# A change to a kernel

A Trainium2 kernel in raw Bass. Each change is traced through the code before it is run; then its result is given, and at the end why.

## The inputs

From the reference program:

~~~python
D_MODEL = 1024
BATCH = 1
SEQ = 256
DEPTH = 1
DEC_BATCH = 8
DEC_SEQ = 8
PAST_LEN = 2048
PAGE_SIZE = 128
SSD_D_INNER = D_MODEL
SSD_HEADDIM = 64
SSD_HEADS = SSD_D_INNER // SSD_HEADDIM
SSD_GROUPS = 2
SSD_STATE = 128
SSD_CONV = 4
SSD_CHUNK = 128
SSD_CONV_DIM = SSD_D_INNER + 2 * SSD_GROUPS * SSD_STATE
S5_WIDTH = D_MODEL
S5_GROUP = 16
S5_GROUPS = S5_WIDTH // S5_GROUP
S5_STATE = 64
IN_PROJ_SPLITS = (
    SSD_D_INNER,
    SSD_D_INNER + SSD_CONV_DIM,
    SSD_D_INNER + SSD_CONV_DIM + SSD_HEADS,
    SSD_D_INNER + SSD_CONV_DIM + SSD_HEADS + S5_WIDTH,
    SSD_D_INNER + SSD_CONV_DIM + SSD_HEADS + S5_WIDTH + D_MODEL,
)
IN_PROJ_DIM = SSD_D_INNER + SSD_CONV_DIM + SSD_HEADS + S5_WIDTH + 2 * D_MODEL
MEM_LEN = 256
MEM_HEADS = 4
MEM_HEAD_DIM = D_MODEL // MEM_HEADS
MOE_GROUPS = 4
MOE_EXPERTS_PER_GROUP = 8
MOE_TOP_K = 2
MOE_D_FF = D_MODEL // 2
NORM_EPS = 1e-6
kernel_name = 'hybrid_ssd_s5_memxattn_hmoe_step'
~~~

The reference program's inputs, by name, type and shape:

~~~text
x_prompt: float32 [1, 256, 1024]
x_sample: float32 [8, 8, 1024]
state_conv: float32 [1, 8, 3, 1536]
state_ssd: float32 [1, 8, 16, 64, 128]
state_s5_re: float32 [1, 8, 64, 64]
state_s5_im: float32 [1, 8, 64, 64]
cache_mem_k: float32 [1, 8, 256, 4, 256]
cache_mem_v: float32 [1, 8, 256, 4, 256]
mem_prompt: float32 [1, 256, 1024]
norm_mix_g: float32 [1, 1024]
w_in: float32 [1, 1024, 5648]
conv_w: float32 [1, 4, 1536]
conv_b: float32 [1, 1536]
ssd_dt_bias: float32 [1, 16]
ssd_a_log: float32 [1, 16]
ssd_d: float32 [1, 16]
ssd_norm_g: float32 [1, 1024]
w_ssd_branch: float32 [1, 1024, 1024]
s5_lambda_re: float32 [1, 64, 64]
s5_lambda_im: float32 [1, 64, 64]
s5_log_step: float32 [1, 64]
s5_b_re: float32 [1, 64, 64, 16]
s5_b_im: float32 [1, 64, 64, 16]
s5_c_re: float32 [1, 64, 16, 64]
s5_c_im: float32 [1, 64, 16, 64]
s5_d: float32 [1, 1024]
w_glu: float32 [1, 1024, 2048]
b_glu: float32 [1, 2048]
w_mix_out: float32 [1, 1024, 1024]
norm_mem_q_g: float32 [1, 1024]
norm_mem_kv_g: float32 [1, 1024]
w_mem_q: float32 [1, 1024, 1024]
w_mem_k: float32 [1, 1024, 1024]
w_mem_v: float32 [1, 1024, 1024]
w_mem_o: float32 [1, 1024, 1024]
norm_ffn_g: float32 [1, 1024]
w_router_group: float32 [1, 1024, 4]
b_router_group: float32 [1, 4]
w_router_expert: float32 [1, 1024, 32]
b_router_expert: float32 [1, 32]
w_exp_gate: float32 [1, 4, 8, 1024, 512]
w_exp_up: float32 [1, 4, 8, 1024, 512]
w_exp_down: float32 [1, 4, 8, 512, 1024]
norm_final_g: float32 [1024]
~~~

## The kernel

This version passes the check below. Parts that the changes do not touch are left out, as marked.

~~~python
from contextlib import ExitStack
import concourse.bass as bass
from concourse import mybir
F32 = mybir.dt.float32
F32R = mybir.dt.float32r
I32 = mybir.dt.int32
ACT = mybir.ActivationFunctionType
ALU = mybir.AluOpType
AX = mybir.AxisListType
P = 128
D = 1024
KT = D // P
NP, NS = 256, 64
T = NP + NS
NB, LS = 8, 8
ROWS = (128, 128, 64)
# ... lines 17 to 29 left out
CH = 2048
RAW = 6
PAIR = 4
CHUNKS = [(x, part, half) for x, part in ((0, 0), (0, 1), (1, 0), (1, 1), (0, 2), (1, 2)) for half in range(2)]
NCH = len(CHUNKS)
GCH = NCH * NE // 2
AHEAD = PAIR
CD0, LO0 = 8, RAW
RING = 6
STAT_SLOTS = 3
COL = {"z": 0, "xbc": D, "dt": D + CD, "u5": D + CD + HEADS, "ga": D + CD + HEADS + D, "gb": D + CD + HEADS + 2 * D}
V_MIX, V_SSD, V_Q, V_KV, V_FFN, V_D5, V_GLU, V_CW, V_CB = 0, 8, 16, 24, 32, 40, 48, 64, 112
BLOCKS = (
    [(f"u5{i}", "w_in", COL["u5"] + BLK * i) for i in range(2)]
    + [(f"xbc{i}", "w_in", COL["xbc"] + BLK * i) for i in range(3)]
# ... lines 45 to 50 stand in the diff
    + [("gv0", "w_glu", 0), ("gg0", "w_glu", D), ("gv1", "w_glu", BLK), ("gg1", "w_glu", D + BLK)]
    + [(f"mx{i}", "w_mix_out", BLK * i) for i in range(2)]
    + [(f"q{i}", "w_mem_q", BLK * i) for i in range(2)]
# ... lines 54 to 60 stand in the diff
    _kind, _i = _name[:-1], int(_name[-1])
    UNIT_LAST += [f"{_kind}{2 * _i + _h}2" if _kind in ("mx", "o") else f"{_kind}{4 * _i + 2 * _h + 1}" for _h in range(2)]
FILL = (
    [("xbc", m) for m in range(CT)]
    + [("mk", m) for m in range(KT)]
# ... lines 66 to 71 stand in the diff
    j += [f"u5{m}" for m in range(KT)]
    j += ["s5h", "cvs"]
    j += [f"bt{q}" for q in range(4)] + [f"ct{q}" for q in range(4)]
    j += [f"m{c}{h}" for c in range(2) for h in range(2)]
    for st in range(NST):
        j += [f"bu{st}r", f"bu{st}i"]
# ... lines 78 to 87 stand in the diff
        if q < 3:
            j += [f"csb{q + 1}{c}" for c in range(NC)]
        for t in (2 * q, 2 * q + 1):
# ... lines 91 to 100 stand in the diff
    j += [f"hq{c}{h}" for c in range(NC) for h in range(2)]
    j += [f"q{m}" for m in range(KT)]
    j += ["sc00", "sc01"]
    for k in range(2 * MH):
        j.append("pt%d%d" % divmod(k, MH))
        if k + 2 < 2 * MH:
            j.append("sc%d%d" % divmod(k + 2, MH))
        j.append("ao%d%d" % divmod(k, MH))
    j += [f"kt0{i}" for i in range(4)]
    for b in range(NB):
        if b < NB - 1:
            j += [f"kt{b + 1}{i}" for i in range(4)]
        if b:
            j.append(f"ot{b - 1}")
        j.append(f"sp{b}")
    j.append(f"ot{NB - 1}")
    j += [f"o{u}{c}" for u in range(4) for c in range(NC)]
    j += [f"ft{c}{h}" for c in range(NC) for h in range(2)]
    j += ["lg", "rk"]
    return j
PLAN = plan()
# ... lines 122 to 134 stand in the diff
).split()
def layer(nc, a, o):
    ctx = ExitStack()
    with ctx:
        def sb(name, shape, dt=F32):
            return ctx.enter_context(nc.sbuf_tensor(name, shape, dt))
        def sem(name):
            return ctx.enter_context(nc.semaphore(name))
        ring_at = (nc.sbuf_base + 31) // 32 * 32
        ring = sb("ring", [P, RING * 4096])
        work_at = (nc.sbuf_base + 31) // 32 * 32
        work = sb("work", [P, 23820])
        def rounded(name, at, cols):
            return nc.alloc_sbuf_tensor_at(name, [P, cols], F32R, offset=at)
        usplit = rounded("usplit", ring_at + 4 * STAT_SLOTS * 4096, 4 * CH)
# ... lines 150 to 153 left out
        slots = [ring[:, 4096 * i:4096 * (i + 1)] for i in range(RING)]
        def w(at, *dims):
            n = 1
            for d in dims:
                n *= d
            v = work[:, at:at + n]
            return view(v, dims)
        def r(at, *dims):
# ... lines 162 to 164 left out
            at += STAT_SLOTS * 4096
            return view(ring[:, at:at + n], dims)
        def view(v, dims):
            names = "abcd"[:len(dims)]
            if len(dims) == 1:
                return v
            kw = {names[i]: dims[i] for i in range(len(dims) - 1)}
            return v.rearrange(f"p ({' '.join(names)}) -> p {' '.join(names)}", **kw)
        ident = sb("ident", [P, P])
        ones = sb("ones", [P, P])
        upto = sb("upto", [P, P])
        before = sb("before", [P, P])
# ... lines 177 to 204 left out
        np_i = sb("np_i", [P, 1], I32)
        cg = sb("cg", [P, NG * NE])
        psum = [ctx.enter_context(nc.psum_tensor(f"bank{i}", [P, 512], F32)) for i in range(8)]
        s = {n: sem(n) for n in SEMS}
        full = [sem(f"full{i}") for i in range(RB)]
        free = [sem(f"free{i}") for i in range(RB)]
        w_in_sem = [sem(f"w_slot{i}") for i in range(STAT_SLOTS)]
        raw_in = [sem(f"raw_in{i}") for i in range(RAW)]
        def bank(job):
            return psum[BANK[job][0]]
        def got(eng, job):
            b, turn = BANK[job]
            eng.wait_ge(full[b], turn + 1)
        def done(eng, job):
            b, turn = BANK[job]
            eng.wait_ge(free[b], turn + 1)
        def emptied(ins, job):
            ins.then_inc(free[BANK[job][0]], 1)
        def unit_raw(u):
            n = SPLIT0 + u // 2
            return slots[n % STAT_SLOTS].rearrange("p (k n) -> p k n", k=KT)[:, :, 256 * (u % 2):256 * (u % 2) + 256]
        def unit_of(name, half=0):
            return 2 * (BIDX[name] - SPLIT0) + half
        block = ctx.enter_context(nc.Block())
        xt = r(0, NC, D)
        hnT = w(0, KT, T)
        u5T = w(2560, KT, T)
        kT = w(5120, KT, MEM)
        vm = w(7168, 2, D)
        xn = [w(5120, D), w(6144, D)]
        st_nat = w(7168, 2, 2, P)
        cv_nat = w(7680, CD)
        memraw = w(9216, 2, D)
        junk = w(11264, D)
        lamrow = w(12288, 3, P)
# ... lines 240 to 272 left out
        wx = r(3072, NC, D)
        bblk = r(6144, 2, NB, P)
        hbuf = [r(8192, NB, P), r(10240, NB, P), w(15616, NB, P), w(16640, NB, P)]
        h0T = r(9216, NB, P)
        s0T = r(11264, D)
        hl = r(8192, D)
        hlo = r(10240, KT, P)
        y = w(13056, KT, T)
        ecs = w(17664, KT, 192)
        btok = w(19200, NC, 2, P)
        cbT = w(19968, NC, 2, P)
        dm = [[w(20736 + 1280 * i, 4, P), w(21248 + 1280 * i, 4, P), w(21760 + 1280 * i, 4, NS)] for i in range(2)]
        ytmp = w(23300, 192)
        dsm = sb("dsm", [P, 12, NC, HEADS])
# ... lines 287 to 293 stand in the diff
        thB = w(9216, KT, T)
        val = w(11776, 4, T)
        th = [w(18176 + 320 * i, T) for i in range(2)]
        h = w(20736, NC, D)
        uhi = [usplit[:, 2 * CH * i:2 * CH * i + CH].rearrange("p (k n) -> p k n", k=KT) for i in range(2)]
        ulo = [usplit[:, 2 * CH * i + CH:2 * CH * (i + 1)].rearrange("p (k n) -> p k n", k=KT) for i in range(2)]
        def op(at):
            return view(ops[at][:, :], (KT, T))
        hn_hi, hn_lo = op(18176), op(0)
        yb_hi, yb_lo = op(9216), op(13056)
        u5_hi, u5_lo = op(13056), op(2560)
        mrg_hi, mrg_lo = op(0), op(15616)
        q_hi, q_lo = op(15360), op(0)
        ao_hi, ao_lo = op(0), op(15360)
# ... lines 308 to 310 left out
        kv = [w(9216, 2, 2, D), view(slots[5], (2, 2, D))]
# ... lines 312 to 324 left out
        xhi, xlo = (view(xsplit[:, D * i:D * (i + 1)], (KT, P)) for i in range(2))
        sil = [w(12032 + 512 * i, TOPF) for i in range(2)]
        hh = [w(13056 + 512 * i, TOPF) for i in range(2)]
        hthi, htlo = ([view(hsplit[:, TOPF * (2 * j + i):TOPF * (2 * j + i + 1)], (4, P)) for i in range(2)]
# ... lines 329 to 340 left out
        def blk(name):
            return slots[BIDX[name] % STAT_SLOTS].rearrange("p (k n) -> p k n", k=KT)
# ... lines 343 to 347 left out
                R = ROWS[c]
                act.activation(hn[0:R], h[0:R, c], ACT.Square, accum_out=ss[0:R, c:c + 1]).then_inc(s["ss"], 1)
                act.wait_ge(s["ss"], n0 + c + 1)
        def keep_last(act, st):
            act.wait_ge(s["s5rot"], st + 1)
            v = sl.rearrange("p r (q s) -> p r q s", q=9)
            act.activation(v[:, :, 0:1, st], sbuf[st % 3][:, :, NP - 1:NP], ACT.Copy)
            act.activation(v[:, :, 1:9, st], sbuf[st % 3][:, :, NP:T].rearrange("p r (b l) -> p r b l", b=NB)[:, :, :, LS - 1],
                           ACT.Copy).then_inc(s["sl"], 1)
        @block.sync
        def _(sp):
            sp.dma_start(xt[:, 0:2, :], a["x_prompt"][0].rearrange("(c p) d -> p c d", p=P)).then_inc(s["ld_x"], 16)
            sp.dma_start(xt[0:NS, 2, :], a["x_sample"].rearrange("b l d -> (b l) d")).then_inc(s["ld_x"], 16)
            sp.dma_start(memraw, a["mem_prompt"][0].rearrange("(c p) d -> p c d", p=P)).then_inc(s["ld_mem"], 16)
# ... lines 362 to 368 stand in the diff
                sp.dma_start(slots[n % STAT_SLOTS].rearrange("p (k n) -> p k n", k=KT), wblock(weight, c0)).then_inc(
                    w_in_sem[n % STAT_SLOTS], 16)
            sp.wait_ge(s["ld_par"], 16 * 13)
            load_block(0)
            sp.wait_ge(s["ld_s5"], 16 * 7)
            for n in range(1, BIDX["ga0"] + 1):
                load_block(n)
            sp.wait_ge(s["y5_full"], NST)
            done(sp, "s5o1")
            for t in range(KT):
                if t == 2:
                    sp.wait_ge(s["out_s5"], 96)
                    sp.wait_ge(s["out_cv"], 32)
                if t >= 4:
# ... lines 383 to 385 left out
            for n in range(BIDX["ga1"], len(BLOCKS)):
                load_block(n)
                if BLOCKS[n][0] == "gb1":
                    sp.wait_ge(s["yn"], KT)
                    sp.dma_start(h[:, 0:2, :], a["x_prompt"][0].rearrange("(c p) d -> p c d", p=P)).then_inc(s["ld_h"], 16)
                    sp.dma_start(h[0:NS, 2, :], a["x_sample"].rearrange("b l d -> (b l) d")).then_inc(s["ld_h"], 16)
            sp.wait_ge(s["glu_used"], KT)
# ... lines 393 to 405 left out
            for name, v in (("chunk_done", CD0), ("lo", LO0), ("hh", 2), ("hthi", 1), ("htlo", 1), ("y_free", 1),
                            ("sc_free", 1), ("xlo", 1)):
                sp.sem_inc(s[name], v)
# ... lines 409 to 417 left out
            def load_group(rr, g, after, skip):
                for m in range(AHEAD, AHEAD + GCH):
                    sp.wait_ge(s["lo"], (rr * NG + g) * GCH + m + 1)
                    sp.sem_inc(s["loads"], 1)
# ... lines 422 to 434 left out
        def _(pool):
# ... lines 436 to 443 left out
            for v, c in ((ident, 0.0), (ones, 1.0), (upto, 1.0), (before, 1.0), (neg, 0.0), (half2, 0.0), (start, 1.0)):
# ... lines 445 to 513 left out
            pool.dma_start(o["mk"][0, 0].rearrange("(c p) a d -> p c (a d)", p=P), kout).then_inc(s["out_k"], 16)
            done(pool, "s5o1")
            done(pool, "s5o0")
# ... lines 517 to 542 left out
        def _(act):
# ... lines 544 to 560 left out
            def root(use, cols=slice(0, NC)):
                act.wait_ge(s["var"], use + 1)
                act.activation(rs0[:, cols], var[:, cols], ACT.Sqrt).then_inc(s["rs0"], 1)
# ... lines 564 to 595 left out
            for m in range(KT):
                got(act, f"u5{m}")
                emptied(act.activation(u5T[:, m], bank(f"u5{m}")[:, 0:T], ACT.Copy), f"u5{m}")
# ... lines 599 to 608 left out
            def fill_evac(kind, m):
                job = f"{kind}{m}"
                got(act, job)
                if kind == "xbc":
# ... lines 613 to 618 left out
                elif kind == "mk":
# ... lines 620 to 622 left out
            def conv_silu(m):
                act.wait_ge(s["convout"], m + 1)
                v = cvout[m % 2]
                act.activation(xcT[:, m, 0:NP], v[:, 0:NP], ACT.Silu)
                src = v[:, 256:344].rearrange("p (b l) -> p b l", b=NB)[:, :, 3:11]
                act.activation(xcT[:, m, NP:T].rearrange("p (b l) -> p b l", b=NB), src, ACT.Silu).then_inc(s["xc"], 1)
            act.wait_ge(s["inj"], 1)
            for st in range(NST):
# ... lines 631 to 643 left out
                        emptied(act.activation(kout[:, st - 24, 512 * hf:512 * hf + 512], bank(job)[:, :], ACT.Copy), job)
                if st == 26:
                    act.wait_ge(s["convout"], CT)
                    act.wait_ge(s["xc"], CT)
                    got(act, "dtT")
                    emptied(act.activation(dtS[0:HEADS], bank("dtT")[0:HEADS, 0:T], ACT.Copy), "dtT")
                if st == 28:
                    act.wait_ge(s["ld_small"], 16 * 7)
                    act.activation(anegb, alog[:, :], ACT.Exp).then_inc(s["sp_e"], 1)
                    act.wait_ge(s["dtx"], 1)
                    q(act.activation(dtl, dte, ACT.Exp))
                    act.activation(dtl, dtl, ACT.Ln, bias=1.0).then_inc(s["sp_e"], 1)
                if 2 <= st <= CT + 1:
                    conv_silu(st - 2)
                if st >= 2:
# ... lines 659 to 668 stand in the diff
            got(act, "ecs")
            act.wait_ge(s["cs_in"], 1)
            act.activation(wend, dtl, ACT.Exp).then_inc(s["wdec"], 1)
            act.activation(etot, tot, ACT.Exp).then_inc(s["etot"], 1)
            emptied(act.activation(ecs[:, :, P:192], bank("ecs")[:, :].rearrange("p (t l) -> p t l", t=KT), ACT.Exp), "ecs")
            for i in range(2):
# ... lines 675 to 680 stand in the diff
                emptied(act.activation(btok[0:R, c].rearrange("p g n -> p (g n)"), bank(f"tb{c}")[0:R, 0:256], ACT.Copy), f"tb{c}")
# ... lines 682 to 687 stand in the diff
            def decay(i):
                for c in range(NC):
                    act.wait_ge(s["csd"], 3 * i + c + 1)
                    d_ = dm[i % 2][c][0:ROWS[c]]
                    act.activation(d_, d_, ACT.Exp).then_inc(s["csm"], 1)
            decay(0)
            for i in range(4):
                for t in (2 * i, 2 * i + 1):
                    if t % 2 and i < 3:
                        decay(i + 1)
                    if t:
                        got(act, f"yx{t - 1}")
                    for hf, k in (("a", 0), ("b", 4)):
# ... lines 701 to 706 stand in the diff
                emptied(act.activation(hlo[:, 4 * i:4 * i + 4].rearrange("p t n -> p (t n)"), bank(f"hl{i}")[:, :],
                                       ACT.Copy), f"hl{i}")
            def split_unit(u):
                if u < UNITS:
                    n = SPLIT0 + u // 2
                    act.wait_ge(w_in_sem[n % STAT_SLOTS], 16 * (n // STAT_SLOTS + 1))
# ... lines 713 to 740 stand in the diff
                got(act, f"ga{m}")
                emptied(act.activation(mrg[:, m], bank(f"ga{m}")[:, 0:T], ACT.Tanh, scale=0.5), f"ga{m}")
            for i in range(4):
                split_unit(unit_of("sb0") + i + 1)
            for m in range(KT):
                if m % 2 == 0:
                    split_unit(unit_of("gb0") + m // 2 + 1)
                got(act, f"gb{m}")
                emptied(act.activation(thB[:, m], bank(f"gb{m}")[:, 0:T], ACT.Tanh, scale=0.5), f"gb{m}")
                if m == 2:
                    act.wait_ge(s["y5_free"], KT)
                    act.activation(u5_hi, u5T, ACT.Copy).then_inc(s["u5_hi"], 1)
            def merged_hi(m):
                act.wait_ge(s["glu_used"], m + 1)
                act.activation(mrg_hi[:, m], mrg[:, m], ACT.Copy).then_inc(s["mrg_hi"], 1)
            for m in range(KT):
                if m % 4 == 0:
                    if m:
                        act.wait_ge(s["glu_used"], m)
                    for k in range(m, m + 4):
                        if k % 2 == 0:
                            split_unit(unit_of(f"gv{m // 4}") + (k - m) // 2 + 1)
# ... lines 763 to 765 left out
                if m % 2 == 0:
                    split_unit(unit_of(f"gg{m // 4}") + m % 4 // 2 + 1)
                got(act, f"gg{m}")
                if m >= 2:
                    act.wait_ge(s["glu_used"], m - 1)
# ... lines 771 to 774 left out
            for i in range(4):
                split_unit(unit_of("mx0") + i + 1)
# ... lines 777 to 784 left out
            for m in range(KT):
                if m % 2 == 0:
                    split_unit(unit_of("q0") + m // 2 + 1)
                got(act, f"q{m}")
                emptied(act.activation(qT[:, m], bank(f"q{m}")[:, 0:T], ACT.Copy, scale=1.0 / 16), f"q{m}")
            split_unit(unit_of("o0", 1))
# ... lines 791 to 831 left out
            for i in range(1, 4):
                split_unit(unit_of("o0") + i + 1)
# ... lines 834 to 846 left out
            with act.Fori(0, npass) as rr:
# ... lines 848 to 858 left out
                def group(g, last):
                    grp = rr * NG + g
                    base = grp * GCH
                    for two in range(NE // 2):
                        b2 = base + two * NCH
                        def silu(x):
                            act.wait_ge(s["chunk_done"], b2 + (2, 6)[x] + CD0)
                            act.activation(sil[x], psum[x][:, :], ACT.Silu).then_inc(s["sil"], 1)
# ... lines 867 to 889 left out
            root(4)
        @block.tensor
        def _(pe):
            at = [0]
            def take(job):
                assert PLAN[at[0]] == job, (PLAN[at[0]], job)
                at[0] += 1
                b, turn = BANK[job]
                if turn:
                    pe.wait_ge(free[b], turn)
                return psum[b]
            def end(ins, job):
                ins.then_inc(full[BANK[job][0]], 1)
            def tr(out, in_, rows=P):
                return nc.tensor.transpose(out, in_, ident[0:rows, 0:rows])
            def have(block_):
                k = BIDX[block_]
                pe.wait_ge(w_in_sem[k % STAT_SLOTS], 16 * (k // STAT_SLOTS + 1))
            def proj(kind, m, src, N):
                job = f"{kind}{m}"
                b = take(job)
                if m % 4 == 0:
                    have(f"{kind}{m // 4}")
                wv = blk(f"{kind}{m // 4}")
                for k in range(KT):
                    ins = nc.tensor.matmul(b[:, 0:N], wv[:, k, P * (m % 4):P * (m % 4 + 1)], src[:, k, 0:N],
                                           start=(k == 0), stop=(k == KT - 1))
                end(ins, job)
            def proj_tok(job, block_, src, c, R):
                b = take(job)
                wv = blk(block_)
                for k in range(KT):
                    ins = nc.tensor.matmul(b[0:R, :], src[:, k, P * c:P * c + R], wv[:, k, :],
                                           start=(k == 0), stop=(k == KT - 1))
                end(ins, job)
# ... lines 925 to 944 left out
            for m in range(KT):
                proj("u5", m, hnT, T)
# ... lines 947 to 985 left out
            al = [ones[:, :], ones[:, :], same_s[:, :, :].rearrange("p b l -> p (b l)")]
            for st in range(NST):
# ... lines 988 to 992 left out
                if st < len(FILL):
                    kind, m = FILL[st]
                    if kind == "xbc":
                        proj("xbc", m, hnT, T)
                    elif kind == "mk":
                        proj("mk", m, mnT, MEM)
# ... lines 999 to 1010 left out
                if st == 26:
                    b = take("dtT")
                    pe.wait_ge(s["ld_small"], 16 * 7)
                    for k in range(KT):
                        ins = nc.tensor.matmul(b[0:HEADS, 0:T], wdt[:, k], hnT[:, k], start=(k == 0), stop=(k == KT - 1))
# ... lines 1016 to 1018 left out
                    done(pe, "dtT")
                    for c in range(NC):
                        R = ROWS[c]
                        ins = tr(b[0:R, HEADS * c:HEADS * (c + 1)], dtS[0:HEADS, P * c:P * c + R], HEADS)
                    end(ins, "dt3")
                if st == 29:
                    b = take("cs")
                    pe.wait_ge(s["dt_ready"], 1)
                    for c in range(NC):
                        R = ROWS[c]
                        nc.tensor.matmul(b[0:R, HEADS * c:HEADS * (c + 1)], up[c], dtA[0:R, c], start=True, stop=True)
                        ins = nc.tensor.matmul(b[0:R, 48 + HEADS * c:48 + HEADS * (c + 1)], al[c], dtA[0:R, c],
                                               start=True, stop=True)
                    end(ins, "cs")
                if st >= 2:
# ... lines 1034 to 1039 stand in the diff
                ins = tr(b[0:NST, P * ri:P * (ri + 1)], sl[:, ri, 0:NST])
            end(ins, "s5o0")
            b = take("s5o1")
            for ri in range(2):
# ... lines 1044 to 1049 stand in the diff
                for j in range(4):
                    ins = tr(b[0:27, P * j:P * (j + 1)], last3[:, 4 * i + j])
                end(ins, f"nc{i}")
            def cum_rows(out, c, head, M):
                R = ROWS[c]
                return nc.tensor.matmul(out, dtA[0:R, c, head:head + 1].to_broadcast([R, M]), up[c], start=True, stop=True)
            b = take("ecs")
            for hd in range(HEADS):
                t, q_ = hd // 2, 64 * (hd % 2)
                ins = cum_rows(b[q_:q_ + 64, NS * t:NS * (t + 1)], 2, hd, HD)
            end(ins, "ecs")
            for i in range(2):
                b = take(f"ecp{i}")
                for hd in range(8 * i, 8 * i + 8):
# ... lines 1064 to 1069 stand in the diff
                for i in range(2):
                    b = take(f"tr{c}{i}")
                    for j in range(4):
                        ins = tr(b[0:R, P * j:P * (j + 1)], xcT[:, 4 * i + j, c0:c0 + R])
                    end(ins, f"tr{c}{i}")
                b = take(f"tb{c}")
                for g in range(2):
                    ins = tr(b[0:R, P * g:P * (g + 1)], xcT[:, 8 + g, c0:c0 + R])
                end(ins, f"tb{c}")
                b = take(f"cb{c}")
                for g in range(2):
# ... lines 1081 to 1086 stand in the diff
                b = take(f"s0{g}")
                end(nc.tensor.matmul(b[:, :], btok[:, 0, g], wx[:, 0, 512 * g:512 * g + 512], start=True, stop=True), f"s0{g}")
            def decays(i):
                for c in range(NC):
                    R = ROWS[c]
                    b = take(f"csb{i}{c}")
                    for j in range(4):
                        ins = cum_rows(b[0:R, P * j:P * j + R], c, 4 * i + j, R)
                    end(ins, f"csb{i}{c}")
            def old_states(t):
                pe.wait_ge(s[f"ld_st{t % 4}"], 16 * (t // 4 + 1))
                for hf, k in (("a", 0), ("b", 4)):
                    b = take(f"h0{t}{hf}")
                    for j in range(4):
# ... lines 1101 to 1103 left out
            old_states(0)
            for i in range(4):
                g = i // 2
                if i < 3:
                    decays(i + 1)
                for t in (2 * i, 2 * i + 1):
                    b = take(f"yi{t}")
                    pe.wait_ge(s["mt"], 3 * i + 3)
                    for c in range(NC):
                        R, mt = ROWS[c], dm[i % 2][c]
                        for q_ in range(2):
                            hd = 2 * t + q_
                            ins = nc.tensor.matmul(b[64 * q_:64 * q_ + 64, P * c:P * c + R], xdt[0:R, c, HD * hd:HD * (hd + 1)],
                                                   mt[0:R, hd % 4, 0:R], start=True, stop=True)
# ... lines 1118 to 1123 stand in the diff
                    done(pe, f"h0{t}b")
                    for k in range(NB):
                        ins = nc.tensor.matmul(b[:, P + LS * k:P + LS * (k + 1)], h0T[:, k],
                                               xcT[:, 10 + g, NP + LS * k:NP + LS * (k + 1)], start=True, stop=True)
                    end(ins, f"yx{t}")
                    pe.wait_ge(s["bblk"], 1)
                    for hf, k in (("a", 0), ("b", 4)):
                        b = take(f"ns{t}{hf}")
                        end(nc.tensor.matmul(b[:, :], wx[0:NS, 2, P * t:P * (t + 1)], bblk[0:NS, g, k:k + 4],
                                             start=True, stop=True), f"ns{t}{hf}")
            for g in range(2):
                b = take(f"s1{g}")
                end(nc.tensor.matmul(b[:, :], btok[:, 1, g], wx[:, 1, 512 * g:512 * g + 512], start=True, stop=True), f"s1{g}")
            done(pe, "s11")
            for i in range(2):
# ... lines 1139 to 1142 left out
            def proj_split(kind, m, hi_, lo_):
                job, u = f"{kind}{m}", unit_of(f"{kind}0") + m // 2
                if kind in ("gv", "gg"):
                    u = unit_of(f"{kind}{m // 4}") + m % 4 // 2
                b = take(job)
                pe.wait_ge(s["wlo"], u + 1)
                for k in range(KT):
                    wh, wl = (v[u % 2][:, k, P * (m % 2):P * (m % 2 + 1)] for v in (uhi, ulo))
                    nc.tensor.matmul(b[:, 0:T], wh, hi_[:, k], start=(k == 0), stop=False)
                    nc.tensor.matmul(b[:, 0:T], wh, lo_[:, k], start=False, stop=False)
                    ins = nc.tensor.matmul(b[:, 0:T], wl, hi_[:, k], start=False, stop=(k == KT - 1))
                end(ins, job)
            def tok_split(kind, i, c, hi_, lo_):
                R, job, u = ROWS[c], f"{kind}{i}{c}", unit_of(f"{kind}0") + i
                b = take(job)
                pe.wait_ge(s["wlo"], u + 1)
                for k in range(KT):
                    th_, tl_ = (v[:, k, P * c:P * c + R] for v in (hi_, lo_))
                    nc.tensor.matmul(b[0:R, 0:256], th_, uhi[u % 2][:, k], start=(k == 0), stop=False)
                    nc.tensor.matmul(b[0:R, 0:256], th_, ulo[u % 2][:, k], start=False, stop=False)
                    ins = nc.tensor.matmul(b[0:R, 0:256], tl_, uhi[u % 2][:, k], start=False, stop=(k == KT - 1))
# ... lines 1164 to 1176 stand in the diff
                proj_split("sb", m, yb_hi, yb_lo)
            for m in range(KT):
                proj_split("gb", m, hn_hi, hn_lo)
            pe.wait_ge(s["u5_lo"], 1)
            for i in range(2):
                for kind in ("gv", "gg"):
                    for m in range(4 * i, 4 * i + 4):
                        proj_split(kind, m, u5_hi, u5_lo)
            pe.wait_ge(s["mrg_lo"], KT)
            for i in range(4):
                for c in range(NC):
                    tok_split("mx", i, c, mrg_hi, mrg_lo)
            def norm_tr(kind, use):
                for c in range(NC):
# ... lines 1191 to 1202 left out
            for m in range(KT):
                proj_split("q", m, q_hi, q_lo)
# ... lines 1205 to 1301 left out
            for c in range(NC):
                R = ROWS[c]
                for c2 in range(c):
                    nc.tensor.matmul(b[0:R, NG * c:NG * (c + 1)], ones[:, 0:R], oh[:, c2], start=(c2 == 0), stop=False)
                nc.tensor.matmul(b[0:R, NG * c:NG * (c + 1)], before[0:R, 0:R], oh[0:R, c], start=(c == 0), stop=True)
            for c in range(NC):
                ins = nc.tensor.matmul(b[:, 16:16 + NG], ones[0:ROWS[c], :], oh[0:ROWS[c], c], start=(c == 0), stop=(c == NC - 1))
# ... lines 1309 to 1396 left out
        def _(dve):
# ... lines 1398 to 1427 left out
            def norm_in(i, kind, c):
# ... lines 1429 to 1434 left out
                dst, v0 = (hnT, V_MIX) if kind == "x" else (mnT, V_KV)
# ... lines 1436 to 1488 left out
            tm = view(tmp512, (NST, S5K))
            tm2 = view(junk[:, 0:512], (NST, S5K))
# ... lines 1491 to 1506 left out
            tj = view(tmp512[:, 0:256], (NB, NST))
# ... lines 1508 to 1518 left out
            def conv(m):
                job = f"xbc{m}"
# ... lines 1521 to 1559 left out
            for st in range(NST):
# ... lines 1561 to 1585 left out
                if st == 27:
                    got(dve, "dt3")
                    dve.wait_ge(s["ld_small"], 16 * 7)
                    TT(dtx[:, 0:2], bank("dt3")[:, 0:32].rearrange("p (c n) -> p c n", c=2),
                       dtb[:, :].unsqueeze(1).to_broadcast([P, 2, HEADS]), ALU.add)
                    emptied(TT(dtx[0:NS, 2], bank("dt3")[0:NS, 32:48], dtb[0:NS, :], ALU.add), "dt3")
                    done(dve, "dt3")
                    q(TS(dtm, dtx, -1.0, None, ALU.mult))
                    TT(dte, dtx, dtm, ALU.min).then_inc(s["dtx"], 1)
                if st == 28:
                    dve.wait_ge(s["dtx"], 1)
                    q(TS(dtm, dtx, 0.0, None, ALU.max))
                    dve.wait_ge(s["sp_e"], 2)
                    q(TT(dt_, dtm, dtl, ALU.add))
                    STT(out=dtA, in0=dt_, scalar=-1.0, in1=anegb.unsqueeze(1).to_broadcast([P, NC, HEADS]),
                        op0=ALU.mult, op1=ALU.mult).then_inc(s["dt_ready"], 1)
                if st == 29:
# ... lines 1603 to 1608 left out
                    TT(dtl, tot, csk, ALU.subtract).then_inc(s["cs_in"], 1)
            y5_read(KT - 1)
            dve.wait_ge(s["wdec"], 1)
# ... lines 1612 to 1626 left out
            for g in range(2):
                ins = TT(bblk[0:NS, g], btok[0:NS, 2, g].unsqueeze(1).to_broadcast([NS, NB, P]),
                         same_s[:, :, 0:1].to_broadcast([NS, NB, P]), ALU.mult)
            ins.then_inc(s["bblk"], 1)
# ... lines 1631 to 1635 left out
            dve.wait_ge(s["etot"], 1)
            def gaps(i):
                for c in range(NC):
# ... lines 1639 to 1646 left out
                    TT(d_, d_, mask.unsqueeze(1).to_broadcast([R, 4, R]), ALU.add).then_inc(s["csd"], 1)
            gaps(0)
            for i in range(4):
                g = i // 2
                for c in range(NC):
                    R, d_ = ROWS[c], dm[i % 2][c][0:ROWS[c]]
                    dve.wait_ge(s["csm"], 3 * i + c + 1)
                    TT(d_, d_, cbT[0:R, c, g, 0:R].unsqueeze(1).to_broadcast([R, 4, R]), ALU.mult).then_inc(s["mt"], 1)
# ... lines 1655 to 1672 left out
                                   ALU.add), job)
            dve.wait_ge(s["out_st0"], 32)
            for g in range(2):
                cols = slice(512 * g, 512 * g + 512)
                q(TT(hl[:, cols].rearrange("p (n d) -> p n d", n=8), s0T[:, cols].rearrange("p (n d) -> p n d", n=8),
                     etot[:, 1, 8 * g:8 * g + 8].unsqueeze(2).to_broadcast([P, 8, HD]), ALU.mult))
                got(dve, f"s1{g}")
                emptied(TT(hl[:, cols], hl[:, cols], bank(f"s1{g}")[:, :], ALU.add), f"s1{g}")
            def split_unit(u):
                if u < UNITS:
                    dve.wait_ge(s["whi"], u + 1)
                    TT(ulo[u % 2], unit_raw(u), uhi[u % 2].bitcast(F32), ALU.subtract).then_inc(s["wlo"], 1)
            def low(part, high, whole, v, count):
                dve.wait_ge(s[part + "_hi"], count)
# ... lines 1687 to 1697 stand in the diff
            q(dve.reciprocal(yr0, yr0))
            q(TT(yr1, yr0, yr0, ALU.mult))
            q(TT(yr1, yr1, yv, ALU.mult))
            q(TS(yr1, yr1, -0.5, 1.5, ALU.mult, ALU.add))
            q(TT(rb, yr0, yr1, ALU.mult))
# ... lines 1703 to 1713 stand in the diff
                got(dve, f"sb{m}")
                done(dve, f"ga{m}")
                emptied(STT(out=mrg[:, m], in0=mrg[:, m], scalar=1.0, in1=bank(f"sb{m}")[:, 0:T], op0=ALU.add, op1=ALU.mult),
                        f"sb{m}")
            done(dve, "sb7")
            split_unit(unit_of("gb0", 1))
            split_unit(unit_of("gb1", 0))
            low("u5", (u5_hi, u5_lo), u5T, lambda x: x, 1)
            split_unit(unit_of("gb1", 1))
            split_unit(unit_of("gv0", 0))
            for m in range(KT):
                if m % 4 == 0:
                    for i in range(2):
                        split_unit(unit_of(f"gv{m // 4}") + i + 1)
                if m % 2 == 0:
                    split_unit(unit_of(f"gg{m // 4}") + m % 4 // 2 + 1)
# ... lines 1730 to 1733 left out
                STT(out=mrg[:, m], in0=v, scalar=0.5, in1=mrg[:, m], op0=ALU.mult, op1=ALU.add).then_inc(s["glu_used"], 1)
# ... lines 1735 to 1738 left out
            for i in range(4):
                split_unit(unit_of("mx0") + i + 1)
# ... lines 1741 to 1763 left out
            for i in range(4):
                split_unit(unit_of("q0") + i + 1)
            split_unit(unit_of("o0", 1))
# ... lines 1767 to 1824 left out
            for i in range(4):
                if i:
                    split_unit(unit_of("o0") + i + 1)
# ... lines 1828 to 1961 left out
_OUTS = [
    ("yp", (1, NP, D)), ("ys", (NB, LS, D)), ("cvp", (1, 1, 3, CD)), ("ssdp", (1, 1, HEADS, HD, STATE)),
    ("rep", (1, 1, S5G, S5N)), ("imp", (1, 1, S5G, S5N)), ("mk", (1, 1, MEM, MH, MD)), ("mv", (1, 1, MEM, MH, MD)),
# ... lines 1965 to 1982 left out
~~~

## The check

Each version is built for the chip and then run in the instruction-level simulator with its race detector on. The run must end, and the outputs must be finite and agree with the reference within bounds. A version can fail by a data race, a semaphore race, a deadlock, NaN or inf, wrong values, a read of memory that it has not written, or a refusal by the build. The simulator fills memory that was never written with NaN and refuses most reads of bytes that still belong to an earlier tile.

## Change 1, to the kernel above

~~~diff
--- before.py
+++ after.py
@@ -45,6 +45,7 @@
     + [(f"mk{i}", "w_mem_k", BLK * i) for i in range(2)]
     + [(f"mv{i}", "w_mem_v", BLK * i) for i in range(2)]
     + [(f"z{i}", "w_in", COL["z"] + BLK * i) for i in range(2)]
+    + [("zout", None, 0)]
     + [(f"ga{i}", "w_in", COL["ga"] + BLK * i) for i in range(2)]
     + [(f"sb{i}", "w_ssd_branch", BLK * i) for i in range(2)]
     + [(f"gb{i}", "w_in", COL["gb"] + BLK * i) for i in range(2)]
@@ -54,7 +55,7 @@
     + [(f"o{i}", "w_mem_o", BLK * i) for i in range(2)]
 )
 BIDX = {b[0]: n for n, b in enumerate(BLOCKS)}
-SPLIT0 = BIDX["z0"]
+SPLIT0 = BIDX["ga0"]
 UNITS = 2 * (len(BLOCKS) - SPLIT0)
 UNIT_LAST = []
 for _name, _, _ in BLOCKS[SPLIT0:]:
@@ -66,6 +67,7 @@
     + [("mv", 2 * n + c) for n in range(2) for c in range(2)]
 )
 LATE = {24: ["ko00", "ko01"], 25: ["ko10", "ko11"], 26: ["dtT"], 27: ["dt3"], 29: ["cs"]}
+Z_AT = {0: 4, 2: 5, 4: 6, 6: 7}
 def plan():
     j = ["par"]
     j += [f"x{c}{h}" for c in range(NC) for h in range(2)]
@@ -78,10 +80,12 @@
         if st < len(FILL):
             j.append(f"{FILL[st][0]}{FILL[st][1]}")
         j += LATE.get(st, [])
-    j += ["s5o0", "s5o1"] + [f"nc{q}" for q in range(3)]
+    j += ["z0", "s5o0", "s5o1", "z1"] + [f"nc{q}" for q in range(3)]
     j += ["ecs"] + [f"ecp{q}" for q in range(2)]
+    j.append("z2")
     for c in range(NC):
         j += [f"tr{c}0", f"tr{c}1", f"tb{c}", f"cb{c}"]
+    j.append("z3")
     j += ["s00", "s01"]
     j += [f"csb0{c}" for c in range(NC)] + ["h00a", "h00b"]
     for q in range(4):
@@ -91,10 +95,12 @@
             j.append(f"yi{t}")
             if t < KT - 1:
                 j += [f"h0{t + 1}a", f"h0{t + 1}b"]
+            if t in Z_AT:
+                j.append(f"z{Z_AT[t]}")
             j += [f"yx{t}", f"ns{t}a", f"ns{t}b"]
     j += ["s10", "s11", "hl0", "hl1"]
-    j += [f"z{m}" for m in range(KT)] + ["ssy"]
-    j += [f"ga{m}" for m in range(KT)] + [f"sb{m}" for m in range(KT)] + [f"gb{m}" for m in range(KT)]
+    j += [f"ga{m}" for m in range(4)] + ["ssy"]
+    j += [f"ga{m}" for m in range(4, KT)] + [f"sb{m}" for m in range(KT)] + [f"gb{m}" for m in range(KT)]
     for h in range(2):
         j += [f"gv{m}" for m in range(4 * h, 4 * h + 4)] + [f"gg{m}" for m in range(4 * h, 4 * h + 4)]
     j += [f"mx{u}{c}" for u in range(4) for c in range(NC)]
@@ -122,13 +128,13 @@
 RB = 6
 BANK = {job: (n % RB, n // RB) for n, job in enumerate(PLAN)}
 assert len(BANK) == len(PLAN)
-LAST = {f"{kind}{i}": f"{kind}{4 * i + 3}" for kind, n in (("u5", 2), ("xbc", 3), ("mk", 2)) for i in range(n)}
+LAST = {f"{kind}{i}": f"{kind}{4 * i + 3}" for kind, n in (("u5", 2), ("xbc", 3), ("mk", 2), ("z", 2)) for i in range(n)}
 LAST.update({f"mv{i}": f"mv{2 * i + 1}" for i in range(2)})
 SEMS = (
     "ld_par ld_x ld_mem ld_small ld_s5 ld_st0 ld_st1 ld_st2 ld_st3 ld_k0 ld_k1 ld_v0 ld_v1 ld_h ld_fin "
     "dve act pool consts rows ss var rs0 xn s5w s5c s5par bx cx inj "
     "tab_half tab_ready tab_used scan s5rot sl y5_full y5_free convout xc "
-    "dtx sp_e dt_ready cs_in wdec etot bblk csd csm mt y_done ysq yr yn glu_used "
+    "zs dtx sp_e dt_ready cs_in wdec etot bblk csd csm mt y_done ysq yr yn glu_used "
     "whi wlo hn_hi hn_lo yb_hi yb_lo u5_hi u5_lo mrg_hi mrg_lo q_hi q_lo ao_hi ao_lo hn2 nmax pexp sb_full ob_full osb zeroed rt_a rt_e rt_oh npass "
     "loads pg gx_full gx_free xhi xlo chunk_done hi lo sil hh t_full hthi htlo y_free sc_full sc_free rgdec fin fy "
     "out_v out_k out_s5 out_cv out_st0 out_st1 out_st2 out_st3 out_hl out_y0 out_y1 out_y2"
@@ -287,7 +293,7 @@
         dtx, dte, dtl, dtm, dt_, dtA, csk, tot, wend, etot = (dsm[:, i] for i in range(10))
         anegb = dsm[:, 10, 0]
         dtS = r(10240, T)
-        zs = [w(20736 + 320 * i, T) for i in range(2)]
+        zT = view(slots[BIDX["zout"] % STAT_SLOTS][:, 0:KT * T], (KT, T))
         ysq = w(9216, KT, T)
         yv, yr0, yr1, rb = (w(21376 + 320 * i, T) for i in range(4))
         mrg = w(15616, KT, T)
@@ -362,7 +368,12 @@
             def load_block(n):
                 name, weight, c0 = BLOCKS[n]
                 m = n - STAT_SLOTS
-                if m >= SPLIT0:
+                if name == "zout":
+                    sp.sem_inc(w_in_sem[n % STAT_SLOTS], 16)
+                    return
+                if m >= 0 and BLOCKS[m][0] == "zout":
+                    sp.wait_ge(s["y_done"], KT)
+                elif m >= SPLIT0:
                     sp.wait_ge(s["wlo"], 2 * (m - SPLIT0) + 2)
                 elif m >= 0:
                     got(sp, LAST[BLOCKS[m][0]])
@@ -659,10 +670,15 @@
                     keep_last(act, st - 2)
             keep_last(act, NST - 2)
             keep_last(act, NST - 1)
+            def keep_z(m):
+                got(act, f"z{m}")
+                emptied(act.activation(zT[:, m], bank(f"z{m}")[:, 0:T], ACT.Copy), f"z{m}")
+            keep_z(0)
             got(act, "s5o0")
             emptied(act.activation(s5out[0:NST, 0:2].rearrange("p a n -> p (a n)"), bank("s5o0")[0:NST, 0:256], ACT.Copy), "s5o0")
             got(act, "s5o1")
             emptied(act.activation(s5out[:, 2:6].rearrange("p a n -> p (a n)"), bank("s5o1")[:, :], ACT.Copy), "s5o1")
+            keep_z(1)
             for i in range(3):
                 got(act, f"nc{i}")
                 emptied(act.activation(ncout[0:27, 512 * i:512 * i + 512], bank(f"nc{i}")[0:27, :], ACT.Copy), f"nc{i}")
@@ -675,6 +691,7 @@
                 got(act, f"ecp{i}")
                 emptied(act.activation(ecs[:, 4 * i:4 * i + 4, 0:P], bank(f"ecp{i}")[:, :].rearrange("p (t l) -> p t l", t=4),
                                        ACT.Exp), f"ecp{i}")
+            keep_z(2)
             for c in range(NC):
                 R = ROWS[c]
                 got(act, f"tb{c}")
@@ -682,6 +699,7 @@
                 got(act, f"cb{c}")
                 emptied(act.activation(cbT[0:R, c, :, 0:R], bank(f"cb{c}")[0:R, 0:2 * P].rearrange(
                     "p (g l) -> p g l", g=2)[:, :, 0:R], ACT.Copy), f"cb{c}")
+            keep_z(3)
             for g in range(2):
                 got(act, f"s0{g}")
                 emptied(act.activation(s0T[:, 512 * g:512 * g + 512], bank(f"s0{g}")[:, :], ACT.Copy), f"s0{g}")
@@ -701,6 +719,8 @@
                         got(act, f"h0{t}{hf}")
                         emptied(act.activation(h0T[:, k:k + 4].rearrange("p b n -> p (b n)"), bank(f"h0{t}{hf}")[:, :],
                                                ACT.Copy), f"h0{t}{hf}")
+                    if t in Z_AT:
+                        keep_z(Z_AT[t])
             act.wait_ge(s["out_st1"], 32)
             for i in range(2):
                 got(act, f"hl{i}")
@@ -713,28 +733,24 @@
                     if u >= 2:
                         got(act, UNIT_LAST[u - 2])
                     act.activation(uhi[u % 2], unit_raw(u), ACT.Copy).then_inc(s["whi"], 1)
+            act.activation(zT, zT, ACT.Silu).then_inc(s["zs"], 1)
             got(act, "s11")
             done(act, "ns7b")
             split_unit(0)
             act.activation(hn_hi, hnT, ACT.Copy).then_inc(s["hn_hi"], 1)
-            for m in range(KT):
-                if m % 2 == 0:
-                    split_unit(unit_of("z0") + m // 2 + 1)
-                got(act, f"z{m}")
-                if m >= 2:
-                    act.wait_ge(s["y_done"], m - 1)
-                emptied(act.activation(zs[m % 2], bank(f"z{m}")[:, 0:T], ACT.Silu), f"z{m}")
+            split_unit(1)
             for m in range(KT):
                 act.wait_ge(s["y_done"], m + 1)
                 act.activation(ysq[:, m], y[:, m], ACT.Square).then_inc(s["ysq"], 1)
-            done(act, "ssy")
-            act.activation(yr0, yv, ACT.Sqrt).then_inc(s["yr"], 1)
             act.wait_ge(s["out_st2"], 32)
             act.wait_ge(s["out_st3"], 32)
             for m in range(KT):
-                if m % 2 == 0:
+                if m % 2 == 0 and m:
                     split_unit(unit_of("ga0") + m // 2 + 1)
-                if m == 2:
+                if m == 4:
+                    done(act, "ssy")
+                    act.activation(yr0, yv, ACT.Sqrt).then_inc(s["yr"], 1)
+                if m == 6:
                     for k in range(KT):
                         act.wait_ge(s["yn"], k + 1)
                         act.activation(yb_hi[:, k], y[:, k], ACT.Copy).then_inc(s["yb_hi"], 1)
@@ -1034,6 +1050,7 @@
                     s5_out(st - 2)
             s5_out(NST - 2)
             s5_out(NST - 1)
+            proj("z", 0, hnT, T)
             pe.wait_ge(s["sl"], NST)
             b = take("s5o0")
             for ri in range(2):
@@ -1044,6 +1061,7 @@
                 for k in range(2):
                     ins = tr(b[:, P * (2 * ri + k):P * (2 * ri + k + 1)], sl[:, ri, NST + P * k:NST + P * (k + 1)])
             end(ins, "s5o1")
+            proj("z", 1, hnT, T)
             pe.wait_ge(s["convout"], CT)
             for i in range(3):
                 b = take(f"nc{i}")
@@ -1064,6 +1082,7 @@
                     t, q_ = hd // 2 - 4 * i, 64 * (hd % 2)
                     ins = cum_rows(b[q_:q_ + 64, P * t:P * (t + 1)], 1, hd, HD)
                 end(ins, f"ecp{i}")
+            proj("z", 2, hnT, T)
             pe.wait_ge(s["xc"], CT)
             for c in range(NC):
                 R, c0 = ROWS[c], P * c
@@ -1081,6 +1100,7 @@
                     ins = nc.tensor.matmul(b[0:R, P * g:P * g + R], xcT[:, 8 + g, c0:c0 + R], xcT[:, 10 + g, c0:c0 + R],
                                            start=True, stop=True)
                 end(ins, f"cb{c}")
+            proj("z", 3, hnT, T)
             done(pe, "tr21")
             done(pe, "tb2")
             for g in range(2):
@@ -1118,6 +1138,8 @@
                     end(ins, f"yi{t}")
                     if t < KT - 1:
                         old_states(t + 1)
+                    if t in Z_AT:
+                        proj("z", Z_AT[t], hnT, T)
                     b = take(f"yx{t}")
                     done(pe, "s01")
                     nc.tensor.matmul(b[:, 0:P], s0T[:, P * t:P * (t + 1)], xcT[:, 10 + g, P:2 * P], start=True, stop=True)
@@ -1164,13 +1186,12 @@
                 end(ins, job)
             pe.wait_ge(s["hn_lo"], 1)
             for m in range(KT):
-                proj_split("z", m, hn_hi, hn_lo)
-            b = take("ssy")
-            pe.wait_ge(s["ysq"], KT)
-            for m in range(KT):
-                ins = nc.tensor.matmul(b[:, 0:T], ones[:, :], ysq[:, m], start=(m == 0), stop=(m == KT - 1))
-            end(ins, "ssy")
-            for m in range(KT):
+                if m == 4:
+                    b = take("ssy")
+                    pe.wait_ge(s["ysq"], KT)
+                    for k in range(KT):
+                        ins = nc.tensor.matmul(b[:, 0:T], ones[:, :], ysq[:, k], start=(k == 0), stop=(k == KT - 1))
+                    end(ins, "ssy")
                 proj_split("ga", m, hn_hi, hn_lo)
             pe.wait_ge(s["yb_lo"], KT)
             for m in range(KT):
@@ -1687,11 +1708,11 @@
                 TT(v(high[1]), v(whole), v(high[0]).bitcast(F32), ALU.subtract).then_inc(s[part + "_lo"], 1)
             split_unit(0)
             low("hn", (hn_hi, hn_lo), hnT, lambda x: x, 1)
+            dve.wait_ge(s["zs"], 1)
             for m in range(KT):
-                if m % 2 == 0:
-                    split_unit(unit_of("z0") + m // 2 + 1)
-                done(dve, f"z{m}")
-                TT(y[:, m], y[:, m], zs[m % 2], ALU.mult).then_inc(s["y_done"], 1)
+                TT(y[:, m], y[:, m], zT[:, m], ALU.mult).then_inc(s["y_done"], 1)
+            split_unit(1)
+            split_unit(2)
             got(dve, "ssy")
             emptied(TS(yv, bank("ssy")[:, 0:T], 1.0 / D, EPS, ALU.mult, ALU.add), "ssy")
             dve.wait_ge(s["yr"], 1)
@@ -1703,11 +1724,10 @@
             for m in range(KT):
                 STT(out=y[:, m], in0=y[:, m], scalar=vec[:, V_SSD + m:V_SSD + m + 1], in1=rb, op0=ALU.mult, op1=ALU.mult)\
                     .then_inc(s["yn"], 1)
-            split_unit(unit_of("ga0", 1))
+            split_unit(3)
             for m in range(KT):
                 low("yb", (yb_hi, yb_lo), y, lambda x: x[:, m], m + 1)
-            for i in range(1, 4):
-                split_unit(unit_of("ga0") + i + 1)
+            split_unit(4)
             for m in range(KT):
                 if m % 2 == 0:
                     split_unit(unit_of("sb0") + m // 2 + 1)
~~~

### Trace

1. Hunks in order.
- BLOCKS gains `("zout", None, 0)` after z1. Indices: u5 0-1, xbc 2-4, mk 5-6, mv 7-8, z 9-10, zout 11, ga 12-13, sb 14-15, gb 16-17.
- `SPLIT0` becomes 12, so z is no longer a split unit.
- `Z_AT` and `plan()`: the z jobs are spread out, and ssy falls after ga3.
- `LAST` gains z0→z3 and z1→z7; SEMS gains `zs`.
- `zs` buffers are replaced by `zT` in slot 11%3 = 2, 2560 of 4096 columns.
- `load_block`: zout becomes a bare `sem_inc` of 16 on `w_in_sem[2]`; its successor waits `y_done`.
- Scalar: `keep_z` copies, one in-place Silu, a reordered ga phase.
- PE: `proj("z", ...)` in fp32 at eight places; ssy inside the ga loop.
- Vector: a `zs` wait, the y product from zT, renumbered `split_unit` calls.

2. Job order on PE against PLAN. z0, s5o0, s5o1, z1, nc, ecs, ecp, z2, tr/tb/cb, z3, s00 match the added `proj` calls. At t=0: yi0, h01a, h01b, z4, yx0; same in both. ssy is taken at m==4, after ga3. The `take` assertion holds for these.

3. Can Scalar hang in `keep_z(4)`? At t=0 it copies h00a and h00b, then waits for z4. PE must first take h01a, six jobs after h00a (csb00, csb01, csb02, h00a, h00b, csb10, csb11, csb12, yi0, h01a). Scalar has already released h00a and h00b. z4 reuses csb10's bank, freed on Vector; part of that loop is left out, but yx0 had needed that same bank before. At t=2, h03a reuses ns1a and z5 reuses csb20, neither read by Scalar. No printed cycle appears; t=4 and t=6 have the same form, now with second-turn state loads.

4. Does the Silu over zT read z7's copy before it finishes? z7's `emptied` raises its free semaphore. Six jobs on (yx6, ns6a, ns6b, yi7, yx7, ns7a) PE waits for that count in `take("ns7a")`. hl0 follows on PE, and Scalar executes `got(act, f"hl{i}")` before the Silu. The copy is therefore complete. The Vector product has `dve.wait_ge(s["zs"], 1)`.

5. Split phase. Units: ga0 0-1, ga1 2-3, sb0 4. Scalar does 0 and 1, the squares, then ga0, ga1, unit 2 (needs ga1), ga2, ga3, unit 3 (needs ga3), `done(act, "ssy")`. Vector does 0, hn low, eight products, units 1 and 2, then `got(dve, "ssy")`. PE ga2 needs wlo 2, and ssy needs ysq 8, already given. After `yr`, Vector makes yn and unit 3. Scalar at m=6 issues unit 4 (needs ga5; PE ga4/5 need wlo 3, present), then waits yn and makes yb_hi. Vector does yb low, then unit 4. It all advances. Removed `y_done` waits guarded the old zs double buffer, which is gone.

6. Load order on SP. n=12 (ga0): m=9, `got(sp, LAST["z0"])` = z3. SP stays here before the state loads, but h00 comes after z3 on PE, so nothing before z3 needs those. n=13 waits z7, after all eight state loads are reached; h07 precedes z7 on PE, and the `for t in range(KT)` loop comes before the load of ga1. n=14 (sb0): m=11 is zout, so `y_done` 8. n=15: m=12, wlo 2. No cycle.

7. Slot 2 contents. Scalar's first zT write follows z0, which PE runs after every mv job, and PE matmuls complete in program order, so mv1's weights have been read. sb0's load follows the eight products. The bytes are guarded, provided each wait on the slot semaphore means what it says.

8. Count of `w_in_sem[2]`: xbc0 (n=2), mk0 (5), mv1 (8), zout (11), sb0 (14), each 16. sb0's readers wait 16*(14//3+1) = 80 = five increments. The final totals agree.

9. Intermediate value: what can meet mv1's wait, 16*(8//3+1) = 48? Intended: loads 2, 5 and 8. Events on SP: load 8 is issued after `got(sp, LAST["mk0"])`, that is mk3. n=9 waits mk7. n=10 waits `LAST["mv0"]`, the job mv1, which closes the use of block mv0 only. n=11 then runs `sp.sem_inc(w_in_sem[n % STAT_SLOTS], 16)` and returns, with no wait whatever. Block mv1 is read by jobs mv2 and mv3 (`LAST` maps block mv1 to job mv3), both still ahead when job mv1 ends.

10. Is load 8's completion ordered before that `sem_inc`? SP issued the DMA but never waited on `w_in_sem[2]`, and job mv1 needed slot 1's block mv0 (index 7), not slot 2. The Trainium skill's DMA page says completion is not FIFO per issuing engine, and that only a load's full count proves its data landed. So 32 from loads 2 and 5 plus 16 from the bare increment make 48 while load 8 may be in flight; PE's wait for block mv1 can pass on the wrong increment. The `have` call for mv is in left-out lines, but `have` is the printed way PE waits for a block, with that value.

11. Was this closed before? Index 11 was ga0, whose m=8 branch ran `got(sp, LAST["mv1"])` = mv3 before its DMA, so PE's wait for 48 had passed before the next increment. The early return for zout skips exactly that wait. By contrast, z0 and z1 loads still take the `got` branch, so slots 0 and 1 stay ordered.

12. Weighing. Job order, split units, zT lifetime and Silu ordering close on printed lines. In time, load 8 probably lands well before job mv1 ends, so values would likely be right. The missing order exists on every schedule, though: two unordered increments, a DMA's and SP's, can both satisfy one wait at 48. With the race detector on, the forecast is a semaphore race on slot 2's load semaphore; a PE read of unloaded weights is its possible consequence.

Verdict before the run: it fails with a semaphore race (chance of passing: 12 in 100).

### Result

The version failed with a semaphore race.

~~~text
SemaphoreRace: SP (I-87) increments semaphore 227:w_slot2 from 48 to 64 and is not ordered after PE (I-3767)'s wait for it >= 48, which can be met by SP (I-82) (incremented it to 48) and also by this update: on hardware the wait may pass after either.
~~~

## Trying a fix

Steps 9 to 11 found it: I-87 is the `zout` `sem_inc`, 48 to 64 on `w_slot2`; I-82 is mv1's load, and I-3767 likely PE's wait for mv1. The repair restores the wait for job mv3 ahead of the increment.

~~~diff
--- before.py
+++ after.py
@@ -370,4 +370,5 @@
                 m = n - STAT_SLOTS
                 if name == "zout":
+                    got(sp, LAST[BLOCKS[m][0]])
                     sp.sem_inc(w_in_sem[n % STAT_SLOTS], 16)
                     return
~~~

At index 11, `m` is 8, so SP waits for mv3, which PE ends only after its wait at 48. The increment to 64 is then ordered behind that wait, and the totals stay the same. Jobs through mv3 need no block above index 8, and `ga0` already waited later, for z3, so the new wait should add no cycle. A second fault in left-out lines, hidden until now, is the remaining risk. Chance of passing: 87 in 100.

The patched version passed the check.

The pass confirms that the wait for mv3 removes the reported race and that no further fault shows in the simulator; the patched version was not run on a chip. The patch cures the fault and gives up nothing of the change, since the next load, `ga0`, already waits for z3. The call that waits for block mv1 is in left-out lines, so the forecast's "which PE ends only after its wait at 48" rests partly on them.

## Why change 1 failed

The message reports a breach of this rule: an increment that could also meet a wait must be ordered after it, or after the increments that it counted. Before the change, the slot-reuse wait ahead of `ga0`'s DMA gave that order. The hazard is real on a chip: a count of 48 that the bare increment helped to fill does not show that load 8's data landed, so PE could read mv1's weights early. That is timing-dependent and not run.

The trace in hindsight. The forecast before the run of the change was right. Steps 9 to 11 decided it, and they hold.

A statement in step 3 is false: "t=4 and t=6 have the same form". At t=4, z6 reuses csb30's bank. At t=6 there is no csb4: h07a reuses h06a's bank, which Scalar itself empties, and z7 reuses yx5's. No deadlock follows, since Scalar copies h06a before it waits for z7.

Step 3 also leans on left-out lines for who frees ns1a and csb20. Step 10 leans on them for the mv call of `have`; the message confirms a PE wait at 48. "Probably lands well before" in step 12 is a guess. The pass of the patched version, which keeps the z changes, supports the conclusions of steps 2 to 7 in the simulator.

To carry over. When a placeholder that loads nothing raises a counting semaphore shared with DMA loads, check, for every wait for a lower count that its increment could help meet, that the increment is ordered after that wait or after the increments that the wait counts, especially if an early return skips the slot-reuse wait.
